# A change to a kernel

A Trainium2 kernel in Tile for eight cores. Each change is traced through the code before it is run; then its result is given, and at the end why.

## The inputs

From the reference program:

~~~python
D_MODEL = 2048
BATCH = 1
SEQ = 128
DEPTH = 2
DEC_BATCH = 1
DEC_SEQ = 256
PAST_LEN = 128
GRID_W = 64
EPS = 1e-6
HEAD_DIM = 128
A_HEADS = D_MODEL // 256
A_KV_HEADS = A_HEADS // 4
A_WIDTH = A_HEADS * HEAD_DIM
KV_WIDTH = A_KV_HEADS * HEAD_DIM
Q_BLOCK = 128
ROPE_THETA = 10000.0
ATTN_SCALE = HEAD_DIM ** -0.5
CHUNK = 128
B_GROUPS = 4
B_WIDTH = D_MODEL // 4
B_GC = B_WIDTH // B_GROUPS
POOL_WINDOWS = (2, 4, 8, 16)
C_GROUPS = 4
C_WIDTH = D_MODEL // 4
C_GC = C_WIDTH // C_GROUPS
N_BRANCH = 3
IN_SPLITS = (A_WIDTH, KV_WIDTH, KV_WIDTH, A_WIDTH, B_WIDTH, B_WIDTH, B_WIDTH, C_WIDTH, C_WIDTH)
IN_COLS = 2 * A_WIDTH + 2 * KV_WIDTH + 3 * B_WIDTH + 2 * C_WIDTH
kernel_name = "hybrid_ctx_prefix_gqa_sgu_pool_step"
_drawn_inputs = setup_float32
def setup_float32(seed: int = 0) -> dict:
    key = jax.random.key(0)
    ks = jax.random.split(key, 32)
    nrm = jax.random.normal
    f32 = jnp.float32
    d = D_MODEL
    return {
        "x_prompt": nrm(ks[0], (BATCH, SEQ, d), f32),
        "x_sample": nrm(ks[1], (DEC_BATCH, DEC_SEQ, d), f32),
        "cache_k": nrm(ks[2], (DEC_BATCH, DEPTH, PAST_LEN, A_KV_HEADS, HEAD_DIM), f32),
        "cache_v": nrm(ks[3], (DEC_BATCH, DEPTH, PAST_LEN, A_KV_HEADS, HEAD_DIM), f32),
        "c": nrm(ks[4], (DEC_BATCH, d), f32),
        "c_ctx": nrm(ks[5], (d,), f32),
        "norm_w": 1.0 + 0.02 * nrm(ks[6], (DEPTH, d), f32),
        "w_ada": 0.5 * d ** -0.5 * nrm(ks[7], (DEPTH, d, 3 * d), f32),
        "b_ada": 0.01 * nrm(ks[8], (DEPTH, 3 * d), f32),
        "w_in": d ** -0.5 * nrm(ks[9], (DEPTH, d, IN_COLS), f32),
        "q_norm_w": 1.0 + 0.02 * nrm(ks[10], (DEPTH, HEAD_DIM), f32),
        "k_norm_w": 1.0 + 0.02 * nrm(ks[11], (DEPTH, HEAD_DIM), f32),
        "sgu_norm_w": 1.0 + 0.02 * nrm(ks[12], (DEPTH, B_WIDTH), f32),
        "w_sgu": CHUNK ** -0.5 * nrm(ks[13], (DEPTH, B_GROUPS, CHUNK, CHUNK), f32),
        "b_sgu": 0.02 * nrm(ks[14], (DEPTH, B_GROUPS, CHUNK), f32),
        "w_pool": C_GC ** -0.5 * nrm(ks[15], (DEPTH, C_GROUPS, C_GC, C_GC), f32),
        "pool_scale": 1.0 + 0.02 * nrm(ks[16], (DEPTH, C_WIDTH), f32),
        "w_br_a": A_WIDTH ** -0.5 * nrm(ks[17], (DEPTH, A_WIDTH, d), f32),
        "w_br_b": B_WIDTH ** -0.5 * nrm(ks[18], (DEPTH, B_WIDTH, d), f32),
        "w_br_c": C_WIDTH ** -0.5 * nrm(ks[19], (DEPTH, C_WIDTH, d), f32),
        "w_merge": d ** -0.5 * nrm(ks[20], (DEPTH, d, N_BRANCH * d), f32),
        "b_merge": 0.01 * nrm(ks[21], (DEPTH, N_BRANCH * d), f32),
        "w_out": d ** -0.5 * nrm(ks[22], (DEPTH, d, d), f32),
        "final_norm_w": 1.0 + 0.02 * nrm(ks[23], (d,), f32),
    }
def setup_float32(seed=0):
    import zlib
    import numpy as np
    out = dict(_drawn_inputs(seed))
    spreads = {}
    factors = {'cache_k': 8.0,
     'cache_v': 7.779,
     'norm_w': 2.845,
     'b_ada': 4.164,
     'q_norm_w': 8.0,
     'k_norm_w': 7.696,
     'sgu_norm_w': 8.0,
     'b_sgu': 8.0,
     'pool_scale': 8.0,
     'b_merge': 8.0,
     'final_norm_w': 8.193}
    for name, (base, spread) in spreads.items():
        noise = np.random.default_rng([zlib.crc32(name.encode()), seed]).standard_normal(out[name].shape)
        drawn = base * np.exp(spread * noise) if base else spread * noise
        out[name] = jnp.asarray(drawn.astype(out[name].dtype))
    for name, factor in factors.items():
        out[name] = (out[name] * factor).astype(out[name].dtype)
    return out
def setup_inputs():
    return {k: jnp.asarray(v).astype(jnp.bfloat16) for k, v in setup_float32(0).items()}
~~~

## The kernel

This version passes the check below. Parts that the changes do not touch are left out, as marked.

~~~python
from contextlib import ExitStack
import ml_dtypes
import numpy as np
import concourse.bass as bass
from concourse import mybir
BF = mybir.dt.bfloat16
F32 = mybir.dt.float32
ALU = mybir.AluOpType
ACT = mybir.ActivationFunctionType
AX = mybir.AxisListType
GROUPS = [list(range(8))]
CORES = ("core_a", "core_b", "hbm")
EPS = 1e-6
SCALE = 128.0 ** -0.5
WINDOWS = (2, 4, 8, 16)
RING = 36
def input_shard_spec():
    return {
        "x_prompt": (None, None, CORES),
        "x_sample": (None, None, CORES),
        "cache_k": (None, None, None, "core_b", None),
        "cache_v": (None, None, None, "core_b", None),
# ... lines 23 to 34 left out
def _pool_matrix(n, w):
    m = np.zeros((n, n), np.float64)
    for t in range(n):
        lo, hi = max(t - w // 2, 0), min(t + w - w // 2, n)
        m[lo:hi, t] = 1.0 / (hi - lo)
        m[t, t] -= 1.0
    return m
# ... lines 42 to 68 left out
class Chain:
    def __init__(self, name, n, seq):
        self.name, self.n, self.seq, self.nt = name, n, seq, n // 128
def kernel(tc, ins, outs):
    with ExitStack() as es:
        _kernel(tc, ins, outs, es)
def _kernel(tc, ins, outs, es):
    nc = tc.nc
    V, A, PE, G, SP = nc.vector, nc.scalar, nc.tensor, nc.gpsimd, nc.sync
    pid = SP.partition_id()
    masks_np, pool_np, rope_np, ident_np = _constants()
    d_masks = nc.inline_tensor(masks_np, name="c_masks")
# ... lines 81 to 84 left out
    PW = es.enter_context(tc.sbuf_pool(name="wts", bufs=1))
    PT = es.enter_context(tc.sbuf_pool(name="work", bufs=2))
    PA = es.enter_context(tc.psum_pool(name="psA", bufs=3))
    PY = es.enter_context(tc.psum_pool(name="psY", bufs=1))
    PM = es.enter_context(tc.psum_pool(name="psM", bufs=2))
    PS = es.enter_context(tc.psum_pool(name="psS", bufs=2))
    S = Chain("S", 256, 0)
    P = Chain("P", 128, 1)
    chains = (S, P)
    def psum(pool, shape, dt, tag):
        return pool.tile(shape, dt, name=f"ps_{tag}", tag=tag)
    for ch in chains:
        n, nt = ch.n, ch.nt
        ch.rx = P1.tile([128, 8, 2, n], BF, name=f"rx{ch.name}")
        ch.rss = [P1.tile([128, 8, nt], F32, name=f"rss{ch.name}{l}") for l in range(3)]
        ch.rkv = P1.tile([128, 8, nt * 130], BF, name=f"rkv{ch.name}")
        ch.rbr = P1.tile([128, 8, 2, n], BF, name=f"rbr{ch.name}")
        ch.rmg = P1.tile([128, 8, 2, n], BF, name=f"rmg{ch.name}")
        ch.x = P1.tile([128, 2, n], F32, name=f"x{ch.name}")
    shared = []
    for ch in chains:
        shared += [ch.rx[:], ch.rkv[:], ch.rbr[:], ch.rmg[:]] + [t[:] for t in ch.rss]
    cc = es.enter_context(tc.collective(replica_groups=GROUPS, shared_outs=shared, sems=24))
    sems = iter(cc.sems)
    es.enter_context(tc.manual_schedule())
    def bcast(recv, send, dims):
        sem = next(sems)
        inc = cc.remote_dma_broadcast_einops(recv, send, remote_sem=sem, repeat=f"R p {dims} -> S p R {dims}")
        cc.wait_inc(sem, inc, acquire=[recv])
    is_bc = pid // 4
    is_c = (pid + 2) // 8
    offX = SP.snap(pid * 256 + is_bc * 2048 + is_c * 512)
    offY = SP.snap(pid * 256 + is_bc * 1024 + is_c * 512 + 1536)
    offW = SP.snap(pid * 128 + is_bc * 1024 + 1024)
    off256 = SP.snap(pid * 256)
    loads = []
    small = []
    def load(src, cols):
        kt = 1024 // cols
        t = PW.tile([128, kt, cols], BF, name="w", tag="w", bufs=RING)
        d = SP.dma_start(out=t[:], in_=src)
        ahead = 4 if len(loads) < 44 else 2
        if len(loads) >= ahead:
            tc.add_manual_dep(d.ins, loads[-ahead].ins.name,
                              mybir.DependencyInfo(mybir.DependencyClass.Sync, mybir.DependencyReason.DATA),
                              reason="leave the DMA queue short for the exchanges")
        loads.append(d)
        if small:
            small.pop(0)()
        return t
    def later(out, src):
        small.append(lambda: SP.dma_start(out=out, in_=src))
    def flush():
        while small:
            small.pop(0)()
    def rows(ap, lo, n):
        return ap[lo:lo + n].rearrange("(k p) c -> p k c", p=128)
    def load_ada(l, i):
        src = ins["w_ada"][l, :, bass.ds(off256 + (2048, 0, 4096)[i], 256)].rearrange("(p k) c -> p k c", k=16)
        return [load(src[:, 4 * q:4 * q + 4, :], 256) for q in range(4)]
    def load_in(l, between=lambda: None):
        w = ins["w_in"][l]
        X, W = [], []
        for q in range(4):
            X.append(load(rows(w[:, bass.ds(offX, 256)], 512 * q, 512), 256))
            if q % 2 == 0:
                W.append(load(rows(w[:, bass.ds(offW, 128)], 512 * q, 1024), 128))
        between()
        Y = [load(rows(w[:, bass.ds(offY, 256)], 512 * q, 512), 256) for q in range(4)]
        return X, W, Y
    def load_merge(l, b):
        w = ins["w_merge"][l][:, bass.ds(off256 + b * 2048, 256)]
        return [load(rows(w, 512 * q, 512), 256) for q in range(4)]
    def load_br(l):
        return ([load(rows(ins["w_br_a"][l], 512 * q, 512), 256) for q in range(2)]
                + [load(rows(ins[nm][l], 0, 512), 256) for nm in ("w_br_b", "w_br_c")])
    def load_out(l):
        return [load(rows(ins["w_out"][l], 512 * q, 512), 256) for q in range(4)]
    class L:
        pass
    ly = [L(), L()]
    vA = P1.tile([16, 128], BF, name="vA")
    vB = P1.tile([32, 128], BF, name="vB")
    V.memset(vA[:], 0.0)
    V.memset(vB[:], 0.0)
    R_NW = 6
    R_BM, R_FN, R_SG, R_PS = 6, 18, 20, 24
    def vec_rows(t, base, nm, l, cols):
        for i in range(3):
            later(t[base + 2 * i:base + 2 * i + 2, :],
                  ins[nm][l, bass.ds(off256 + cols[i], 256)].rearrange("(r q) -> r q", r=2))
    craw = P1.tile([128, 2, 16], BF, name="craw")
    ident = P1.tile([128, 128], BF, name="ident")
    for ch in chains:
        ch.xt = P1.tile([128, ch.nt, 256], BF, name=f"xt{ch.name}")
        A.dma_start(out=ch.xt[:], in_=ins["x_sample" if ch is S else "x_prompt"][0].rearrange("(t p) c -> p t c", p=128))
    A.dma_start(out=craw[:, 0, :], in_=ins["c"].rearrange("o (p k) -> (o p) k", k=16))
    A.dma_start(out=craw[:, 1, :], in_=ins["c_ctx"].rearrange("(p k) -> p k", k=16))
    A.dma_start(out=ident[:], in_=d_ident[:, :])
    vec_rows(vA, 0, "b_ada", 0, (2048, 0, 4096))
    later(vA[R_NW:R_NW + 4, :], ins["norm_w"].rearrange("l (r q) -> (l r) q", r=2))
    ly[0].ada = [load_ada(0, 0), load_ada(0, 1)]
    mk = P1.tile([128, 16], F32, name="mk")
    rope = P1.tile([128, 2, 2, 128], F32, name="rope")
    qkw = P1.tile([128, 2, 2, 128], BF, name="qkw")
    poolm = P1.tile([128, 2, 640], BF, name="poolm")
    M_A, M_B, M_C, ISK, NOTK, NOTB, HA, HB, HC, KV0, KV1, G0, G1 = [mk[:, i:i + 1] for i in range(13)]
    def load_side(l):
        y = ly[l]
        for j, nm in ((0, "q_norm_w"), (1, "k_norm_w")):
            later(qkw[:, l, j, :], ins[nm][l:l + 1, :].partition_broadcast(128))
        if l == 0:
            later(rope[:], d_rope[:, :].rearrange("p (j t d) -> p j t d", j=2, t=2))
        y.ck = P1.tile([128, 128], BF, name=f"ck{l}")
        later(y.ck[:], ins["cache_k"][0, l, :, 0, :])
        y.vs = P1.tile([128, 3, 128], BF, name=f"vs{l}")
        later(y.vs[:, 2, :], ins["cache_v"][0, l, :, 0, :])
        y.ws = P1.tile([128, 2, 128], BF, name=f"ws{l}")
        later(y.ws[:], ins["w_sgu"][l].rearrange("g p q -> p g q"))
        y.wp = P1.tile([128, 2, 128], BF, name=f"wp{l}")
        later(y.wp[:], ins["w_pool"][l].rearrange("g p q -> p g q"))
        y.bs = P1.tile([128, 2, 128], BF, name=f"bs{l}")
        later(y.bs[:], ins["b_sgu"][l:l + 1].rearrange("o g q -> o (g q)").partition_broadcast(128))
        if l == 0:
            later(poolm[:], d_pool[bass.ds(pid, 1), :, :].rearrange("o p (g f) -> p (o g) f", g=2))
    later(mk[:], d_masks[bass.ds(pid, 1), :, :].rearrange("o p f -> p (o f)"))
    load_side(0)
    ly[0].win = load_in(0)
    vec_rows(vB, R_BM, "b_merge", 0, (0, 2048, 4096))
    vec_rows(vB, R_BM + 6, "b_merge", 1, (0, 2048, 4096))
    vec_rows(vB, 0, "b_ada", 1, (2048, 0, 4096))
    later(vB[R_FN:R_FN + 2, :], ins["final_norm_w"].rearrange("(r q) -> r q", r=2))
    later(vB[R_SG:R_SG + 4, :], ins["sgu_norm_w"].rearrange("l (r q) -> (l r) q", r=2))
    later(vB[R_PS:R_PS + 4, :], ins["pool_scale"].rearrange("l (r q) -> (l r) q", r=2))
    load_side(1)
    for l in range(2):
# ... lines 221 to 229 left out
    negh = P1.tile([128, 8], F32, name="negh")
    V.memset(negh[:], -0.5)
    ones = P1.tile([128, 1], BF, name="ones")
    V.memset(ones[:], 1.0)
    def rsqrt(out, in_, scale):
        k = in_.shape[1]
        t = PT.tile([128, k], F32, name="rsq", tag="rsq", bufs=4)
        V.tensor_scalar(out=t[:], in0=in_, scalar1=scale, scalar2=EPS, op0=ALU.mult, op1=ALU.add)
        G.tensor_tensor(out=out, in0=t[:], in1=negh[:, 0:k], op=ALU.pow)
    cvec = P1.tile([128, 16, 2], BF, name="cvec")
    th = PT.tile([128, 2, 16], F32, name="th", tag="th", bufs=1)
    A.activation(th[:], craw[:], ACT.Tanh, scale=0.5)
    cs = PT.tile([128, 2, 16], F32, name="cs", tag="cs", bufs=1)
    V.scalar_tensor_tensor(out=cs[:], in0=th[:], scalar=1.0, in1=craw[:], op0=ALU.add, op1=ALU.mult)
    V.tensor_scalar(out=cvec[:].rearrange("p k s -> p s k"), in0=cs[:], scalar1=0.5, scalar2=None, op0=ALU.mult)
    for ch in chains:
        n, nt = ch.n, ch.nt
        ss = PT.tile([128, nt], F32, name=f"ss{ch.name}", tag=f"ss{ch.name}", bufs=2)
        junk = PT.tile([128, 256], BF, name="junk", tag="junk")
        for t in range(nt):
            A.activation(junk[:], ch.xt[:, t, :], ACT.Square, accum_out=ss[:, t:t + 1])
        bcast(ch.rss[0][:], ss[:], "f")
    for ch in chains:
        n, nt = ch.n, ch.nt
        for ct in range(2):
# ... lines 255 to 258 left out
    identf = P1.tile([128, 128], F32, name="identf")
    V.tensor_copy(identf[:], ident[:])
    vcA = P1.tile([128, 16], F32, name="vcA")
    vcB = P1.tile([128, 32], F32, name="vcB")
    def transpose_vec(dst, src, k):
        ps = psum(PS, [128, k], BF, "s")
        PE.transpose(ps[:], src[:], ident[0:k, 0:k])
        V.tensor_copy(dst[:], ps[:])
    def ada_mm(l, i):
        y = ly[l]
        ps = psum(PS, [128, 2, 2], F32, "s")
        for k in range(16):
            for ct in range(2):
                PE.matmul(ps[:, ct, :], y.ada[i][k // 4][:, k % 4, ct * 128:ct * 128 + 128], cvec[:, k, :],
                          start=(k == 0 and ct == 0), stop=(k == 15), skip_group_check=True)
        b = vcA[:, 2 * i:2 * i + 2] if l == 0 else vcB[:, 2 * i:2 * i + 2]
        return ps, b.unsqueeze(2).to_broadcast([128, 2, 2])
    def modulation(l):
        y = ly[l]
        y.a = P1.tile([128, 2, 2], F32, name=f"moda{l}")
        ps, bias = ada_mm(l, 0)
        V.tensor_tensor(out=y.a[:], in0=ps[:], in1=bias, op=ALU.add)
        V.scalar_tensor_tensor(out=y.a[:], in0=y.a[:], scalar=1.0,
                               in1=vcA[:, R_NW + 2 * l:R_NW + 2 * l + 2].unsqueeze(2).to_broadcast([128, 2, 2]),
                               op0=ALU.add, op1=ALU.mult)
        y.sh = P1.tile([128, 2, 2], F32, name=f"modsh{l}")
        ps, bias = ada_mm(l, 1)
        V.tensor_tensor(out=y.sh[:], in0=ps[:], in1=bias, op=ALU.add)
    def modulation_gate(l):
        y = ly[l]
        y.gate = P1.tile([128, 2, 2], F32, name=f"gate{l}")
        ps, bias = ada_mm(l, 2)
        V.tensor_tensor(out=y.gate[:], in0=ps[:], in1=bias, op=ALU.add)
        V.tensor_scalar(out=y.gate[:], in0=y.gate[:], scalar1=0.5, scalar2=None, op0=ALU.mult)
    mI = {}
    bmh = P1.tile([128, 12], F32, name="bmh")
    def tables_once():
        transpose_vec(vcB, vB, 32)
        gh = P1.tile([128, 2], F32, name="gh")
        V.tensor_scalar(out=gh[:], in0=mk[:, 11:13], scalar1=HB, scalar2=None, op0=ALU.mult)
        G0h, G1h = gh[:, 0:1], gh[:, 1:2]
        for nm, col in (("kv0", KV0), ("kv1", KV1), ("g0", G0h), ("g1", G1h), ("b", M_B)):
            mI[nm] = P1.tile([128, 128], BF, name=f"mI{nm}")
            V.tensor_scalar(out=mI[nm][:], in0=ident[:], scalar1=col, scalar2=None, op0=ALU.mult)
        V.tensor_scalar(out=bmh[:], in0=vcB[:, R_BM:R_BM + 12], scalar1=0.5, scalar2=None, op0=ALU.mult)
    def tables_rope(l):
        y = ly[l]
        y.Cq = P1.tile([128, 2, 128], F32, name=f"Cq{l}")
        y.Sq = P1.tile([128, 2, 128], F32, name=f"Sq{l}")
        y.Ck = P1.tile([128, 2, 128], F32, name=f"Ck{l}")
        y.Sk = P1.tile([128, 2, 128], F32, name=f"Sk{l}")
        y.CkP = P1.tile([128, 128], F32, name=f"CkP{l}")
        qw, kw = qkw[:, l, 0, :], qkw[:, l, 1, :]
        cos, sin = rope[:, 0], rope[:, 1]
        for Ct, St, w in ((y.Ck, y.Sk, kw), (y.Cq, y.Sq, qw)):
            V.tensor_tensor(out=Ct[:], in0=cos, in1=w.unsqueeze(1).to_broadcast([128, 2, 128]), op=ALU.mult)
            wv = w.rearrange("p (a j f) -> p a j f", a=2, j=2)
            for t in range(2):
                sv = sin[:, t].rearrange("p (a j f) -> p a j f", a=2, j=2)
                ov = St[:, t].rearrange("p (a j f) -> p a j f", a=2, j=2)
                for j in range(2):
                    V.tensor_tensor(out=ov[:, :, j, :], in0=sv[:, :, j, :], in1=wv[:, :, 1 - j, :], op=ALU.mult)
        V.tensor_scalar(out=y.Ck[:], in0=y.Ck[:], scalar1=ISK, scalar2=NOTK, op0=ALU.mult, op1=ALU.add)
        V.tensor_scalar(out=y.Sk[:], in0=y.Sk[:], scalar1=ISK, scalar2=None, op0=ALU.mult)
        V.tensor_scalar(out=y.CkP[:], in0=kw, scalar1=ISK, scalar2=NOTK, op0=ALU.mult, op1=ALU.add)
    def tables_mix(l):
        y = ly[l]
        y.kT = {"S": P1.tile([128, 384], BF, name=f"kTS{l}"), "P": P1.tile([128, 128], BF, name=f"kTP{l}")}
        pk = psum(PS, [128, 128], BF, "s")
        PE.transpose(pk[:], y.ck[:], ident[:])
        A.activation(y.kT["S"][:, 256:384], pk[:], ACT.Copy)
        y.M = P1.tile([128, 2, 640], BF, name=f"M{l}")
        V.tensor_copy(y.M[:], poolm[:])
        ps = psum(PS, [128, 2, 128], F32, "s")
        for g in range(2):
            PE.matmul(ps[:, g, :], y.ws[:, g, :], mI["b"][:], start=True, stop=True)
        for lo in (0, 256 + 128, 512):
            V.tensor_tensor(out=y.M[:, :, lo:lo + 128], in0=ps[:], in1=poolm[:, :, lo:lo + 128], op=ALU.add)
        y.W2 = P1.tile([128, 2, 128], BF, name=f"W2{l}")
        V.tensor_scalar(out=y.W2[:], in0=y.wp[:], scalar1=M_C, scalar2=None, op0=ALU.mult)
        V.tensor_tensor(out=y.W2[:], in0=y.W2[:], in1=mI["b"][:].unsqueeze(1).to_broadcast([128, 2, 128]), op=ALU.add)
        y.sc = P1.tile([128, 2], F32, name=f"sc{l}")
        V.tensor_scalar(out=y.sc[:], in0=vcB[:, R_SG + 2 * l:R_SG + 2 * l + 2], scalar1=M_B, scalar2=None, op0=ALU.mult)
        V.scalar_tensor_tensor(out=y.sc[:], in0=vcB[:, R_PS + 2 * l:R_PS + 2 * l + 2], scalar=M_C, in1=y.sc[:],
                               op0=ALU.mult, op1=ALU.add)
        V.tensor_scalar(out=y.bs[:], in0=y.bs[:], scalar1=M_B, scalar2=None, op0=ALU.mult)
    def norm_r(l, ch):
        n, nt = ch.n, ch.nt
        tot = PT.tile([128, nt], F32, name="tot", tag=f"tot{ch.name}")
        V.tensor_reduce(out=tot[:], in_=ch.rss[l][:].rearrange("p r t -> p t r"), axis=AX.X, op=ALU.add)
        r = PT.tile([128, nt], F32, name="rtok", tag=f"rtok{ch.name}")
        rsqrt(r[:], tot[:], 1.0 / 2048)
        ps = psum(PS, [128, n], F32, "s")
        for t in range(nt):
            PE.matmul(ps[:, t * 128:t * 128 + 128], r[:, t:t + 1].to_broadcast([128, 128]), identf[:], start=True, stop=True)
        return ps
    def norm_first(ch, ps):
        ch.xr = PT.tile([128, 2, ch.n], F32, name="xr", tag=f"mm{ch.name}", bufs=2)
        V.tensor_tensor(out=ch.xr[:], in0=ch.x[:], in1=ps[:].unsqueeze(1).to_broadcast([128, 2, ch.n]), op=ALU.mult)
    def apply_first(ch):
        y, q = ly[0], ch.seq
        send = PT.tile([128, 2, ch.n], BF, name=f"xs{ch.name}", tag=f"xs{ch.name}", bufs=1)
        V.tensor_scalar(out=send[:, 0, :], in0=ch.xr[:, 0, :], scalar1=y.a[:, 0, q:q + 1], scalar2=y.sh[:, 0, q:q + 1],
                        op0=ALU.mult, op1=ALU.add)
        A.activation(send[:, 1, :], ch.xr[:, 1, :], ACT.Identity, scale=y.a[:, 1, q:q + 1], bias=y.sh[:, 1, q:q + 1])
        bcast(ch.rx[:], send[:], "i n")
    def norm_h(l, ch):
        n, nt = ch.n, ch.nt
        ps = norm_r(l, ch)
        if l < 2:
            y = ly[l]
            send = PT.tile([128, 2, n], BF, name=f"xs{ch.name}", tag=f"xs{ch.name}", bufs=1)
            for ct in range(2):
                tmp = PT.tile([128, n], F32, name="htmp", tag=f"htmp{ch.name}")
                V.scalar_tensor_tensor(out=tmp[:], in0=ch.x[:, ct, :], scalar=y.a[:, ct, ch.seq:ch.seq + 1], in1=ps[:],
                                       op0=ALU.mult, op1=ALU.mult)
                A.activation(send[:, ct, :], tmp[:], ACT.Identity, bias=y.sh[:, ct, ch.seq:ch.seq + 1])
            bcast(ch.rx[:], send[:], "i n")
            return
        xw = PT.tile([128, 2, n], BF, name=f"xs{ch.name}", tag=f"xs{ch.name}", bufs=1)
        for ct in range(2):
            V.scalar_tensor_tensor(out=xw[:, ct, :], in0=ch.x[:, ct, :], scalar=vcB[:, R_FN + ct:R_FN + ct + 1], in1=ps[:],
                                   op0=ALU.mult, op1=ALU.mult)
        pt = psum(PS, [128, nt, 256], BF, "s")
        for t in range(nt):
            for ct in range(2):
                PE.transpose(pt[:, t, ct * 128:ct * 128 + 128], xw[:, ct, t * 128:t * 128 + 128], ident[:])
        send = PT.tile([128, nt, 256], BF, name=f"xf{ch.name}", tag=f"xf{ch.name}", bufs=1)
        A.activation(send[:], pt[:], ACT.Copy)
        rx = ch.rx[:].rearrange("p r i n -> p r (i n)")
        bcast(rx, send[:].rearrange("p t c -> p (t c)"), "f")
        src = rx.rearrange("p r (t c) -> p r t c", t=nt)
        dst = outs[1] if ch is S else outs[0]
        for t in range(nt):
            SP.dma_start(out=dst[0, t * 128:t * 128 + 128, :].rearrange("p (r c) -> p r c", r=8), in_=src[:, :, t, :])
    def proj_tok(l, ch, k):
        X, W, Y = ly[l].win
        st, sp = k == 0, k == 15
        for t in range(ch.nt):
            ht = ch.rx[:, k // 2, k % 2, t * 128:t * 128 + 128]
            PE.matmul(ch.tok[t][:, 0:256], ht, X[k // 4][:, k % 4, :], start=st, stop=sp, skip_group_check=True)
            PE.matmul(ch.tok[t][:, 256:384], ht, W[k // 8][:, k % 8, :], start=False, stop=sp, skip_group_check=True)
    def proj_y(l, ch, k):
        X, W, Y = ly[l].win
        for ct in range(2):
            PE.matmul(ch.yps[:, ct, :], Y[k // 4][:, k % 4, ct * 128:ct * 128 + 128], ch.rx[:, k // 2, k % 2, :],
                      start=k == 0 and ct == 0, stop=k == 15, skip_group_check=True)
    def proj_start(ch):
        ch.tok = [psum(PA, [128, 384], F32, "a") for _ in range(ch.nt)]
    def post_w(l, ch):
        y, nt = ly[l], ch.nt
        send = PT.tile([128, nt * 130], BF, name="kvs", tag=f"kvs{ch.name}", bufs=1)
        ssv = send[:, nt * 128:].rearrange("p (t j) -> p t j", j=2)
        ch.rq = PT.tile([128, nt, 2], F32, name="rq", tag=f"rq{ch.name}")
        ss = PT.tile([128, nt, 3], F32, name="ss3", tag=f"ss3{ch.name}")
        st = PT.tile([128, nt, 2], F32, name="st3", tag=f"st3{ch.name}")
        for j in (2, 0, 1):
            for t in range(nt):
                junk = PT.tile([128, 128], BF, name="junk2", tag="junk2")
                A.activation(junk[:], ch.tok[t][:, j * 128:j * 128 + 128], ACT.Square, accum_out=ss[:, t, 2:3] if j == 2 else st[:, t, j:j + 1])
        rk = PT.tile([128, nt], F32, name="rk", tag=f"rk{ch.name}")
        rsqrt(rk[:], ss[:, :, 2], 1.0 / 128)
        s2 = PT.tile([128, nt], F32, name="s2", tag=f"s2{ch.name}")
        V.tensor_tensor(out=s2[:], in0=st[:, :, 0], in1=st[:, :, 1], op=ALU.add)
        V.tensor_copy(ssv[:, :, 0], s2[:])
        V.tensor_tensor(out=ssv[:, :, 1], in0=s2[:], in1=ssv[:, :, 0], op=ALU.subtract)
        tmp = []
        if ch is S:
            for t in range(nt):
                ps = ch.tok[t]
                t1 = PT.tile([128, 128], F32, name="t1", tag="t1")
                t2 = PT.tile([128, 128], F32, name="t2", tag="t2")
                V.tensor_tensor(out=t1[:], in0=ps[:, 256:384], in1=y.Ck[:, t], op=ALU.mult)
                sw = ps[:, 256:384].rearrange("p (a j f) -> p a j f", a=2, j=2)
                so = t2[:].rearrange("p (a j f) -> p a j f", a=2, j=2)
                sk = y.Sk[:, t].rearrange("p (a j f) -> p a j f", a=2, j=2)
                for j in range(2):
                    V.tensor_tensor(out=so[:, :, j, :], in0=sw[:, :, 1 - j, :], in1=sk[:, :, j, :], op=ALU.mult)
                V.tensor_tensor(out=t1[:], in0=t1[:], in1=t2[:], op=ALU.add)
                tmp.append(t1)
        rw = PT.tile([128, nt], F32, name="rw", tag=f"rw{ch.name}")
        V.tensor_scalar(out=rw[:], in0=rk[:], scalar1=ISK, scalar2=NOTK, op0=ALU.mult, op1=ALU.add)
        for t in range(nt):
            dst = send[:, t * 128:t * 128 + 128]
            if ch is P:
                V.scalar_tensor_tensor(out=dst, in0=ch.tok[t][:, 256:384], scalar=rw[:, t:t + 1], in1=y.CkP[:], op0=ALU.mult, op1=ALU.mult)
            else:
                V.tensor_scalar(out=dst, in0=tmp[t][:], scalar1=rw[:, t:t + 1], scalar2=None, op0=ALU.mult)
        bcast(ch.rkv[:], send[:], "f")
        rsqrt(ch.rq[:].rearrange("p t j -> p (t j)"), st[:].rearrange("p t j -> p (t j)"), 1.0 / 128)
        ch.rqs = PT.tile([128, nt, 2], F32, name="rqs", tag=f"rqs{ch.name}")
        V.tensor_scalar(out=ch.rqs[:], in0=ch.rq[:], scalar1=SCALE, scalar2=None, op0=ALU.mult)
        ch.z = PT.tile([128, nt, 256], BF, name="z", tag=f"z{ch.name}", bufs=1)
        ch.qT = PT.tile([128, 2, ch.n], BF, name="qT", tag=f"qT{ch.name}", bufs=1)
    def post_q(l, ch, t):
        y, ps = ly[l], ch.tok[t]
        A.activation(ch.z[:, t, :], ps[:, 0:256], ACT.Copy)
        qb = PT.tile([128, 2, 128], BF, name="qb", tag="qb")
        u1 = PT.tile([128, 2, 128], F32, name="u1", tag="u1", bufs=1)
        u2 = PT.tile([128, 2, 128], F32, name="u2", tag="u2", bufs=1)
        for h in range(2):
            r = ch.rqs[:, t, h:h + 1]
            pq = ps[:, h * 128:h * 128 + 128]
            if ch is P:
                V.scalar_tensor_tensor(out=qb[:, h], in0=pq, scalar=r, in1=qkw[:, l, 0, :], op0=ALU.mult, op1=ALU.mult)
                continue
            V.scalar_tensor_tensor(out=u1[:, h], in0=pq, scalar=r, in1=y.Cq[:, t], op0=ALU.mult, op1=ALU.mult)
            sw = pq.rearrange("p (a j f) -> p a j f", a=2, j=2)
            so = u2[:, h].rearrange("p (a j f) -> p a j f", a=2, j=2)
            sq = y.Sq[:, t].rearrange("p (a j f) -> p a j f", a=2, j=2)
            for j in range(2):
                V.scalar_tensor_tensor(out=so[:, :, j, :], in0=sw[:, :, 1 - j, :], scalar=r, in1=sq[:, :, j, :],
                                       op0=ALU.mult, op1=ALU.mult)
        if ch is S:
            V.tensor_tensor(out=qb[:], in0=u1[:], in1=u2[:], op=ALU.add)
        return qb
    def post_qT(ch, t, qb):
        pt = psum(PS, [128, 2, 128], BF, "s")
        for h in range(2):
            PE.transpose(pt[:, h, :], qb[:, h, :], ident[:])
        A.activation(ch.qT[:, :, t * 128:t * 128 + 128], pt[:], ACT.Copy)
    def post_y(ch):
        n = ch.n
        ty = PT.tile([128, 2, n], F32, name="ty", tag=f"ty{ch.name}", bufs=1)
        A.activation(ty[:], ch.yps[:], ACT.Tanh, scale=0.5)
        ch.sy = PT.tile([128, 2, n], BF, name="sy", tag=f"sy{ch.name}", bufs=1)
        V.scalar_tensor_tensor(out=ch.sy[:], in0=ty[:], scalar=1.0, in1=ch.yps[:], op0=ALU.add, op1=ALU.mult)
        ch.ya = PT.tile([128, 2, n], BF, name="ya", tag=f"ya{ch.name}", bufs=1)
        V.tensor_scalar(out=ch.ya[:], in0=ch.sy[:], scalar1=HA, scalar2=None, op0=ALU.mult)
    filler = []
    def fill(n):
        for _ in range(n):
            if filler:
                filler.pop(0)()
    def queue_merge(l, ch, pieces):
        y, n = ly[l], ch.n
        ch.tg = PT.tile([128, 3, 2, n], F32, name="tg", tag=f"tg{ch.name}", bufs=1)
        box, out = {}, []
        def piece(b, ct, q):
            if ct == 0 and q == 0:
                box[b] = psum(PM, [128, 2, n], F32, "m")
            ps = box[b]
            step = 16 // pieces
            for k in range(q * step, q * step + step):
                PE.matmul(ps[:, ct, :], y.wm[b][k // 4][:, k % 4, ct * 128:ct * 128 + 128], ch.rx[:, k // 2, k % 2, :],
                          start=(k == 0), stop=(k == 15))
            if q == pieces - 1 and ct == 1:
                for c in range(2):
                    A.activation(ch.tg[:, b, c, :], ps[:, c, :], ACT.Tanh, scale=0.5,
                                 bias=bmh[:, l * 6 + b * 2 + c:l * 6 + b * 2 + c + 1])
        for b in range(3):
            for ct in range(2):
                for q in range(pieces):
                    out.append(lambda b=b, ct=ct, q=q: piece(b, ct, q))
        return out
    def queue_proj(l, ch, post):
        def piece(i):
            if i == 0:
                proj_start(ch)
            if i == 4:
                post()
                ch.yps = psum(PY, [128, 2, ch.n], F32, "y")
            for k in range(4 * (i % 4), 4 * (i % 4) + 4):
                (proj_tok if i < 4 else proj_y)(l, ch, k)
        return [lambda i=i: piece(i) for i in range(8)]
    def attn_start(l, ch):
        y, n, nt = ly[l], ch.n, ch.nt
        ch.rk = rk = ch.rkv[:, :, 0:nt * 128].rearrange("p r (t d) -> p r t d", t=nt)
        ch.kT = kT = y.kT[ch.name]
        ch.nk = kT.shape[1] // 128
        pk = psum(PS, [128, n], F32, "s")
        for t in range(nt):
            PE.matmul(pk[:, t * 128:t * 128 + 128], rk[:, 0, t, :], mI["kv0"][:], start=True, stop=False)
            PE.matmul(pk[:, t * 128:t * 128 + 128], rk[:, 1, t, :], mI["kv1"][:], start=False, stop=True)
        A.activation(kT[:, 0:n], pk[:], ACT.Copy)
        rs = ch.rkv[:, 4:6, nt * 128:].rearrange("p r (t j) -> p t r j", j=2)
        sv = PT.tile([128, nt], F32, name="sv", tag=f"sv{ch.name}")
        V.tensor_reduce(out=sv[:], in_=rs, axis=AX.XY, op=ALU.add)
        ch.rv = PT.tile([128, nt], F32, name="rv", tag=f"rv{ch.name}")
        rsqrt(ch.rv[:], sv[:], 1.0 / 512)
        ch.pu = pu = psum(PS, [128, 2, n], F32, "s")
        for g in range(2):
            for t in range(nt):
                o = pu[:, g, t * 128:t * 128 + 128]
                PE.matmul(o, rk[:, 4 + g, t, :], mI["g0"][:], start=True, stop=False)
                PE.matmul(o, rk[:, 6 + g, t, :], mI["g1"][:], start=False, stop=True)
        ch.vs = vs = y.vs if ch is S else PT.tile([128, 1, 128], BF, name="vP", tag="vP")
        G.tensor_scalar(out=vs[:, 0:nt, :], in0=rk[:, 2], scalar1=KV0, scalar2=None, op0=ALU.mult)
        vt = PT.tile([128, nt, 128], BF, name="vt", tag=f"vt{ch.name}", bufs=1)
        G.tensor_scalar(out=vt[:], in0=rk[:, 3], scalar1=KV1, scalar2=None, op0=ALU.mult)
        G.tensor_tensor(out=vs[:, 0:nt, :], in0=vs[:, 0:nt, :], in1=vt[:], op=ALU.add)
        ch.pT = PT.tile([128, ch.nk, 2, n], BF, name="pT", tag=f"pT{ch.name}", bufs=1)
        ch.units = [(t, h) for t in range(nt) for h in range(2)]
        ch.prob, ch.stat = {}, {}
    def score(ch, u):
        t, h = u
        T = ch.nk * 128
        sc = psum(PA, [128, T], F32, "a")
        PE.matmul(sc[:], ch.qT[:, h, t * 128:t * 128 + 128], ch.kT[:], start=True, stop=True)
        mx = PT.tile([128, 3], F32, name="mx", tag="mx", bufs=4)
        V.tensor_reduce(out=mx[:, 0:1], in_=sc[:], axis=AX.X, op=ALU.max, negate=True)
        p = PT.tile([128, T], BF, name="p", tag=f"p{ch.name}", bufs=4 if ch is S else 2)
        A.activation(p[:], sc[:], ACT.Exp, bias=mx[:, 0:1], accum_out=mx[:, 2:3])
        ch.prob[u], ch.stat[u] = p, mx
    def scale_p(ch, u):
        p, mx = ch.prob[u], ch.stat[u]
        V.reciprocal(mx[:, 1:2], mx[:, 2:3])
        V.tensor_scalar(out=p[:], in0=p[:], scalar1=mx[:, 1:2], scalar2=None, op0=ALU.mult)
    def turn(ch, u, eng):
        t, h = u
        p = ch.prob[u]
        pt = psum(PS, [128, ch.nk, 128], BF, "s")
        for j in range(ch.nk):
            PE.transpose(pt[:, j, :], p[:, j * 128:j * 128 + 128], ident[:])
        if eng is A:
            A.activation(ch.pT[:, :, h, t * 128:t * 128 + 128], pt[:], ACT.Copy)
        else:
            V.tensor_copy(ch.pT[:, :, h, t * 128:t * 128 + 128], pt[:])
    def mix_start(l, ch):
        y, n, nt = ly[l], ch.n, ch.nt
        V.tensor_scalar(out=ch.rv[:], in0=ch.rv[:], scalar1=M_B, scalar2=NOTB, op0=ALU.mult, op1=ALU.add)
        for t in range(nt):
            V.tensor_scalar(out=ch.z[:, t, :], in0=ch.z[:, t, :], scalar1=ch.rv[:, t:t + 1], scalar2=None, op0=ALU.mult)
        ch.ue = PT.tile([128, 2, n], BF, name="ue", tag=f"ue{ch.name}", bufs=1)
        V.scalar_tensor_tensor(out=ch.ue[:], in0=ch.pu[:], scalar=HC, in1=ch.sy[:], op0=ALU.add, op1=ALU.mult)
    def mix_mid(l, ch):
        y, n, nt = ly[l], ch.n, ch.nt
        pd = psum(PS, [128, 2, n], F32, "s")
        for g in range(2):
            for t in range(nt):
                m = y.M[:, g, t * 256:t * 256 + 256] if ch is S else y.M[:, g, 512:640]
                PE.matmul(pd[:, g, :], ch.z[:, t, g * 128:g * 128 + 128], m, start=(t == 0), stop=(t == nt - 1))
        ch.dT = PT.tile([128, 2, n], BF, name="dT", tag=f"dT{ch.name}", bufs=1)
        A.activation(ch.dT[:], pd[:], ACT.Copy)
    def mix_end(l, ch):
        y, n, nt = ly[l], ch.n, ch.nt
        po = psum(PS, [128, 2, n], F32, "s")
        for g in range(2):
            PE.matmul(po[:, g, :], y.W2[:, g, :], ch.dT[:, g, :], start=True, stop=True)
        ch.bo = bo = PT.tile([128, 2, n], BF, name="bo", tag=f"bo{ch.name}", bufs=1)
        for g in range(2):
            V.scalar_tensor_tensor(out=bo[:, g, :].rearrange("p (t q) -> p t q", t=nt),
                                   in0=po[:, g, :].rearrange("p (t q) -> p t q", t=nt), scalar=y.sc[:, g:g + 1],
                                   in1=y.bs[:, g, :].unsqueeze(1).to_broadcast([128, nt, 128]), op0=ALU.mult, op1=ALU.add)
    def attn_end(l, ch):
        n = ch.n
        V.tensor_tensor(out=ch.bo[:], in0=ch.bo[:], in1=ch.ue[:], op=ALU.mult)
        at = psum(PM, [128, 2, n], F32, "m")
        for j in range(ch.nk):
            PE.matmul(at[:], ch.vs[:, j, :], ch.pT[:, j], start=(j == 0), stop=(j == ch.nk - 1))
        V.tensor_tensor(out=ch.ya[:], in0=at[:], in1=ch.ya[:], op=ALU.mult)
        V.tensor_tensor(out=ch.bo[:], in0=ch.bo[:], in1=ch.ya[:], op=ALU.add)
        bcast(ch.rbr[:], ch.bo[:], "i n")
    def branches(l, ch):
        y, n = ly[l], ch.n
        acc = None
        for b, (lo, hi) in enumerate(((0, 8), (8, 12), (12, 16))):
            ps = psum(PM, [128, 2, n], F32, "m")
            for ct in range(2):
                for k in range(lo, hi):
                    PE.matmul(ps[:, ct, :], y.wbr[k // 4][:, k % 4, ct * 128:ct * 128 + 128], ch.rbr[:, k // 2, k % 2, :],
                              start=(k == lo), stop=(k == hi - 1))
            m = PT.tile([128, 2, n], F32, name="mm", tag=f"mm{ch.name}", bufs=2)
            V.scalar_tensor_tensor(out=m[:], in0=ch.tg[:, b], scalar=1.0, in1=ps[:], op0=ALU.add, op1=ALU.mult)
            if acc is not None:
                dst = m if b == 1 else PT.tile([128, 2, n], BF, name="mgs", tag=f"mgs{ch.name}", bufs=1)
                V.tensor_tensor(out=dst[:], in0=m[:], in1=acc[:], op=ALU.add)
                m = dst
            acc = m
        bcast(ch.rmg[:], acc[:], "i n")
    def out_proj(l, ch):
        y, n, nt = ly[l], ch.n, ch.nt
        ps = psum(PM, [128, 2, n], F32, "m")
        sq = PT.tile([128, 2, n], BF, name="sq", tag=f"sq{ch.name}", bufs=1)
        for ct in range(2):
            for k in range(16):
                PE.matmul(ps[:, ct, :], y.wo[k // 4][:, k % 4, ct * 128:ct * 128 + 128], ch.rmg[:, k // 2, k % 2, :],
                          start=(k == 0), stop=(k == 15))
        for ct in range(2):
            V.scalar_tensor_tensor(out=ch.x[:, ct, :], in0=ps[:, ct, :], scalar=y.gate[:, ct, ch.seq:ch.seq + 1],
                                   in1=ch.x[:, ct, :], op0=ALU.mult, op1=ALU.add)
            A.activation(sq[:, ct], ch.x[:, ct], ACT.Square)
        ch.sq = sq
    def row_sums(l, ch):
        nt = ch.nt
        pss = psum(PS, [128, nt], F32, "s")
        for t in range(nt):
            for ct in range(2):
                PE.matmul(pss[:, t:t + 1], ch.sq[:, ct, t * 128:t * 128 + 128], ones[:], start=(ct == 0), stop=(ct == 1))
        ss = PT.tile([128, nt], F32, name=f"ss{ch.name}", tag=f"ss{ch.name}", bufs=2)
        V.tensor_copy(ss[:], pss[:])
        bcast(ch.rss[l + 1][:], ss[:], "f")
    first = [norm_r(0, ch) for ch in chains]
    for ch, ps in zip(chains, first):
        norm_first(ch, ps)
    transpose_vec(vcA, vA, 16)
    modulation(0)
    for ch in chains:
        apply_first(ch)
    for l in range(2):
        u = [(t, h) for t in range(2) for h in range(2)]
        proj_start(S)
        for k in range(16):
            if l == 0 and k == 12:
                tables_once()
                tables_rope(0)
                tables_mix(0)
            proj_tok(l, S, k)
        post_w(l, S)
        if l == 1:
            out_proj(0, P)
        S.yps = psum(PY, [128, 2, S.n], F32, "y")
        for k in range(16):
            if l == 1 and k == 8:
                row_sums(0, P)
            proj_y(l, S, k)
        ms = queue_merge(l, S, 2)
        filler.extend(ms[:7] + queue_proj(l, P, lambda: post_w(l, P)) + ms[7:])
        qS = [post_q(l, S, t) for t in range(2)]
        if l == 1:
            fill(1)
            norm_h(1, P)
        post_y(S)
        fill(4 - l)
        for t in range(2):
            post_qT(S, t, qS[t])
        fill(1)
        attn_start(l, S)
        fill(1)
        score(S, u[0])
        score(S, u[1])
        mix_start(l, S)
        fill(1)
        score(S, u[2])
        score(S, u[3])
        mix_mid(l, S)
        scale_p(S, u[0])
        scale_p(S, u[1])
        fill(2)
        turn(S, u[0], V)
        turn(S, u[1], A)
        mix_end(l, S)
        scale_p(S, u[2])
        scale_p(S, u[3])
        fill(2)
        turn(S, u[2], V)
        turn(S, u[3], A)
        fill(2)
        attn_end(l, S)
        fill(2)
        qP = post_q(l, P, 0)
        post_y(P)
        if l == 0:
            tables_rope(1)
        fill(99)
        post_qT(P, 0, qP)
        modulation_gate(l)
        attn_start(l, P)
        score(P, u[0])
        score(P, u[1])
        branches(l, S)
        mix_start(l, P)
        scale_p(P, u[0])
        scale_p(P, u[1])
        filler.extend(queue_merge(l, P, 1))
        fill(1)
        mix_mid(l, P)
        turn(P, u[0], V)
        turn(P, u[1], A)
        fill(1)
        mix_end(l, P)
        attn_end(l, P)
        kv = P1.tile([128, 4, 128], BF, name=f"kvout{l}")
        A.activation(kv[:], P.rkv[:, 0:4, 0:128], ACT.Copy)
        for j in range(2):
            SP.dma_start(out=outs[2 + j][0, l, :, :, :], in_=kv[:, 2 * j:2 * j + 2, :])
        if l == 1:
            fill(99)
        fill(1)
        out_proj(l, S)
        fill(1)
        row_sums(l, S)
        if l == 0:
            tables_mix(1)
            fill(99)
            modulation(1)
        norm_h(l + 1, S)
        branches(l, P)
    out_proj(1, P)
    row_sums(1, P)
    norm_h(2, P)
~~~

## The check

Each version is built for the chip and then run in the instruction-level simulator with its race detector on. The run must end, and the outputs must be finite and agree with the reference within bounds. A version can fail by a data race, a semaphore race, a deadlock, NaN or inf, wrong values, a read of memory that it has not written, or a refusal by the build. The simulator fills memory that was never written with NaN and refuses most reads of bytes that still belong to an earlier tile. Tile gives a tile its slot at its first write; tiles of one tag take their slots in the order in which the code first writes them, while other ready work may be reordered; a deadlock over slots is found when the kernel is built.

## Change 1, to the kernel above

~~~diff
--- before.py
+++ after.py
@@ -119,16 +119,21 @@
     off256 = SP.snap(pid * 256)
     loads = []
     small = []
+    hold = {}
+    def wait_for(a, b):
+        tc.add_manual_dep(a.ins, b.ins.name,
+                          mybir.DependencyInfo(mybir.DependencyClass.Sync, mybir.DependencyReason.DATA),
+                          reason="leave the DMA queue short for the exchanges")
     def load(src, cols):
         kt = 1024 // cols
         t = PW.tile([128, kt, cols], BF, name="w", tag="w", bufs=RING)
         d = SP.dma_start(out=t[:], in_=src)
         ahead = 4 if len(loads) < 44 else 2
         if len(loads) >= ahead:
-            tc.add_manual_dep(d.ins, loads[-ahead].ins.name,
-                              mybir.DependencyInfo(mybir.DependencyClass.Sync, mybir.DependencyReason.DATA),
-                              reason="leave the DMA queue short for the exchanges")
+            wait_for(d, loads[-ahead])
         loads.append(d)
+        for i in hold.pop(len(loads), ()):
+            wait_for(d, i)
         if small:
             small.pop(0)()
         return t
@@ -169,10 +174,10 @@
     V.memset(vB[:], 0.0)
     R_NW = 6
     R_BM, R_FN, R_SG, R_PS = 6, 18, 20, 24
-    def vec_rows(t, base, nm, l, cols):
-        for i in range(3):
-            later(t[base + 2 * i:base + 2 * i + 2, :],
-                  ins[nm][l, bass.ds(off256 + cols[i], 256)].rearrange("(r q) -> r q", r=2))
+    def vec_rows(t, base, src, n):
+        later(t[base:base + 2 * n, :].rearrange("(b r) q -> b r q", r=2),
+              src[:, bass.ds(off256, 256)].rearrange("b (r q) -> b r q", r=2))
+    PART = (1, 0, 2)
     craw = P1.tile([128, 2, 16], BF, name="craw")
     ident = P1.tile([128, 128], BF, name="ident")
     for ch in chains:
@@ -181,7 +186,7 @@
     A.dma_start(out=craw[:, 0, :], in_=ins["c"].rearrange("o (p k) -> (o p) k", k=16))
     A.dma_start(out=craw[:, 1, :], in_=ins["c_ctx"].rearrange("(p k) -> p k", k=16))
     A.dma_start(out=ident[:], in_=d_ident[:, :])
-    vec_rows(vA, 0, "b_ada", 0, (2048, 0, 4096))
+    vec_rows(vA, 0, ins["b_ada"][0].rearrange("(b c) -> b c", b=3), 3)
     later(vA[R_NW:R_NW + 4, :], ins["norm_w"].rearrange("l (r q) -> (l r) q", r=2))
     ly[0].ada = [load_ada(0, 0), load_ada(0, 1)]
     mk = P1.tile([128, 16], F32, name="mk")
@@ -210,9 +215,8 @@
     later(mk[:], d_masks[bass.ds(pid, 1), :, :].rearrange("o p f -> p (o f)"))
     load_side(0)
     ly[0].win = load_in(0)
-    vec_rows(vB, R_BM, "b_merge", 0, (0, 2048, 4096))
-    vec_rows(vB, R_BM + 6, "b_merge", 1, (0, 2048, 4096))
-    vec_rows(vB, 0, "b_ada", 1, (2048, 0, 4096))
+    vec_rows(vB, R_BM, ins["b_merge"].rearrange("l (b c) -> (l b) c", b=3), 6)
+    vec_rows(vB, 0, ins["b_ada"][1].rearrange("(b c) -> b c", b=3), 3)
     later(vB[R_FN:R_FN + 2, :], ins["final_norm_w"].rearrange("(r q) -> r q", r=2))
     later(vB[R_SG:R_SG + 4, :], ins["sgu_norm_w"].rearrange("l (r q) -> (l r) q", r=2))
     later(vB[R_PS:R_PS + 4, :], ins["pool_scale"].rearrange("l (r q) -> (l r) q", r=2))
@@ -271,7 +275,7 @@
             for ct in range(2):
                 PE.matmul(ps[:, ct, :], y.ada[i][k // 4][:, k % 4, ct * 128:ct * 128 + 128], cvec[:, k, :],
                           start=(k == 0 and ct == 0), stop=(k == 15), skip_group_check=True)
-        b = vcA[:, 2 * i:2 * i + 2] if l == 0 else vcB[:, 2 * i:2 * i + 2]
+        b = (vcA if l == 0 else vcB)[:, 2 * PART[i]:2 * PART[i] + 2]
         return ps, b.unsqueeze(2).to_broadcast([128, 2, 2])
     def modulation(l):
         y = ly[l]
@@ -294,13 +298,14 @@
     bmh = P1.tile([128, 12], F32, name="bmh")
     def tables_once():
         transpose_vec(vcB, vB, 32)
+        V.tensor_scalar(out=bmh[:], in0=vcB[:, R_BM:R_BM + 12], scalar1=0.5, scalar2=None, op0=ALU.mult)
+    def tables_masks():
         gh = P1.tile([128, 2], F32, name="gh")
         V.tensor_scalar(out=gh[:], in0=mk[:, 11:13], scalar1=HB, scalar2=None, op0=ALU.mult)
         G0h, G1h = gh[:, 0:1], gh[:, 1:2]
         for nm, col in (("kv0", KV0), ("kv1", KV1), ("g0", G0h), ("g1", G1h), ("b", M_B)):
             mI[nm] = P1.tile([128, 128], BF, name=f"mI{nm}")
             V.tensor_scalar(out=mI[nm][:], in0=ident[:], scalar1=col, scalar2=None, op0=ALU.mult)
-        V.tensor_scalar(out=bmh[:], in0=vcB[:, R_BM:R_BM + 12], scalar1=0.5, scalar2=None, op0=ALU.mult)
     def tables_rope(l):
         y = ly[l]
         y.Cq = P1.tile([128, 2, 128], F32, name=f"Cq{l}")
@@ -342,12 +347,16 @@
         V.scalar_tensor_tensor(out=y.sc[:], in0=vcB[:, R_PS + 2 * l:R_PS + 2 * l + 2], scalar=M_C, in1=y.sc[:],
                                op0=ALU.mult, op1=ALU.add)
         V.tensor_scalar(out=y.bs[:], in0=y.bs[:], scalar1=M_B, scalar2=None, op0=ALU.mult)
-    def norm_r(l, ch):
-        n, nt = ch.n, ch.nt
+    def row_rms(l, ch):
+        nt = ch.nt
         tot = PT.tile([128, nt], F32, name="tot", tag=f"tot{ch.name}")
         V.tensor_reduce(out=tot[:], in_=ch.rss[l][:].rearrange("p r t -> p t r"), axis=AX.X, op=ALU.add)
         r = PT.tile([128, nt], F32, name="rtok", tag=f"rtok{ch.name}")
         rsqrt(r[:], tot[:], 1.0 / 2048)
+        return r
+    def norm_r(l, ch):
+        n, nt = ch.n, ch.nt
+        r = row_rms(l, ch)
         ps = psum(PS, [128, n], F32, "s")
         for t in range(nt):
             PE.matmul(ps[:, t * 128:t * 128 + 128], r[:, t:t + 1].to_broadcast([128, 128]), identf[:], start=True, stop=True)
@@ -358,14 +367,17 @@
     def apply_first(ch):
         y, q = ly[0], ch.seq
         send = PT.tile([128, 2, ch.n], BF, name=f"xs{ch.name}", tag=f"xs{ch.name}", bufs=1)
-        V.tensor_scalar(out=send[:, 0, :], in0=ch.xr[:, 0, :], scalar1=y.a[:, 0, q:q + 1], scalar2=y.sh[:, 0, q:q + 1],
+        d = V.tensor_scalar(out=send[:, 0, :], in0=ch.xr[:, 0, :], scalar1=y.a[:, 0, q:q + 1], scalar2=y.sh[:, 0, q:q + 1],
                         op0=ALU.mult, op1=ALU.add)
         A.activation(send[:, 1, :], ch.xr[:, 1, :], ACT.Identity, scale=y.a[:, 1, q:q + 1], bias=y.sh[:, 1, q:q + 1])
+        if ch is P:
+            wait_for(d, loads[13])
         bcast(ch.rx[:], send[:], "i n")
+        return d
     def norm_h(l, ch):
         n, nt = ch.n, ch.nt
         ps = norm_r(l, ch)
-        if l < 2:
+        if True:
             y = ly[l]
             send = PT.tile([128, 2, n], BF, name=f"xs{ch.name}", tag=f"xs{ch.name}", bufs=1)
             for ct in range(2):
@@ -374,23 +386,35 @@
                                        op0=ALU.mult, op1=ALU.mult)
                 A.activation(send[:, ct, :], tmp[:], ACT.Identity, bias=y.sh[:, ct, ch.seq:ch.seq + 1])
             bcast(ch.rx[:], send[:], "i n")
-            return
+    def final_send(ch):
+        n, nt = ch.n, ch.nt
         xw = PT.tile([128, 2, n], BF, name=f"xs{ch.name}", tag=f"xs{ch.name}", bufs=1)
         for ct in range(2):
-            V.scalar_tensor_tensor(out=xw[:, ct, :], in0=ch.x[:, ct, :], scalar=vcB[:, R_FN + ct:R_FN + ct + 1], in1=ps[:],
-                                   op0=ALU.mult, op1=ALU.mult)
+            V.tensor_scalar(out=xw[:, ct, :], in0=ch.x[:, ct, :], scalar1=vcB[:, R_FN + ct:R_FN + ct + 1], scalar2=None,
+                            op0=ALU.mult)
         pt = psum(PS, [128, nt, 256], BF, "s")
         for t in range(nt):
             for ct in range(2):
                 PE.transpose(pt[:, t, ct * 128:ct * 128 + 128], xw[:, ct, t * 128:t * 128 + 128], ident[:])
         send = PT.tile([128, nt, 256], BF, name=f"xf{ch.name}", tag=f"xf{ch.name}", bufs=1)
         A.activation(send[:], pt[:], ACT.Copy)
-        rx = ch.rx[:].rearrange("p r i n -> p r (i n)")
-        bcast(rx, send[:].rearrange("p t c -> p (t c)"), "f")
-        src = rx.rearrange("p r (t c) -> p r t c", t=nt)
+        ch.rf = ch.rx[:].rearrange("p r i n -> p r (i n)")
+        bcast(ch.rf, send[:].rearrange("p t c -> p (t c)"), "f")
+    def final_store(ch):
+        n, nt = ch.n, ch.nt
+        r = row_rms(2, ch)
+        src = ch.rf.rearrange("p r (t c) -> p r t c", t=nt)
         dst = outs[1] if ch is S else outs[0]
         for t in range(nt):
-            SP.dma_start(out=dst[0, t * 128:t * 128 + 128, :].rearrange("p (r c) -> p r c", r=8), in_=src[:, :, t, :])
+            for half in range(2):
+                o = PW.tile([128, 4, 256], BF, name="w", tag="w", bufs=RING)
+                i = src[:, 4 * half:4 * half + 4, t, :]
+                if half == 0:
+                    V.tensor_scalar(out=o[:], in0=i, scalar1=r[:, t:t + 1], scalar2=None, op0=ALU.mult)
+                else:
+                    A.activation(o[:], i, ACT.Copy, scale=r[:, t:t + 1])
+                SP.dma_start(out=dst[0, t * 128:t * 128 + 128, half * 1024:half * 1024 + 1024].rearrange("p (r c) -> p r c", r=4),
+                             in_=o[:])
     def proj_tok(l, ch, k):
         X, W, Y = ly[l].win
         st, sp = k == 0, k == 15
@@ -653,16 +677,16 @@
         norm_first(ch, ps)
     transpose_vec(vcA, vA, 16)
     modulation(0)
-    for ch in chains:
-        apply_first(ch)
+    dS = apply_first(S)
+    wait_for(loads[11], dS)
+    apply_first(P)
     for l in range(2):
         u = [(t, h) for t in range(2) for h in range(2)]
         proj_start(S)
         for k in range(16):
-            if l == 0 and k == 12:
-                tables_once()
+            if l == 0 and k == 14:
+                tables_masks()
                 tables_rope(0)
-                tables_mix(0)
             proj_tok(l, S, k)
         post_w(l, S)
         if l == 1:
@@ -674,14 +698,17 @@
             proj_y(l, S, k)
         ms = queue_merge(l, S, 2)
         filler.extend(ms[:7] + queue_proj(l, P, lambda: post_w(l, P)) + ms[7:])
+        if l == 0:
+            tables_once()
         qS = [post_q(l, S, t) for t in range(2)]
-        if l == 1:
-            fill(1)
-            norm_h(1, P)
         post_y(S)
         fill(4 - l)
         for t in range(2):
             post_qT(S, t, qS[t])
+        if l == 1:
+            norm_h(1, P)
+        else:
+            tables_mix(0)
         fill(1)
         attn_start(l, S)
         fill(1)
@@ -734,16 +761,22 @@
             SP.dma_start(out=outs[2 + j][0, l, :, :, :], in_=kv[:, 2 * j:2 * j + 2, :])
         if l == 1:
             fill(99)
+            branches(1, P)
+            out_proj(1, S)
+            row_sums(1, S)
+            final_send(S)
+            out_proj(1, P)
+            row_sums(1, P)
+            final_send(P)
+            final_store(S)
+            final_store(P)
+            break
         fill(1)
-        out_proj(l, S)
+        out_proj(0, S)
         fill(1)
-        row_sums(l, S)
-        if l == 0:
-            tables_mix(1)
-            fill(99)
-            modulation(1)
-        norm_h(l + 1, S)
-        branches(l, P)
-    out_proj(1, P)
-    row_sums(1, P)
-    norm_h(2, P)
+        row_sums(0, S)
+        tables_mix(1)
+        fill(99)
+        modulation(1)
+        norm_h(1, S)
+        branches(0, P)
~~~

### Trace

1. Hunks in order.
- `load` gains `wait_for` and an empty `hold` dict.
- `vec_rows` becomes one DMA per vector group; `PART=(1, 0, 2)`; the `vec_rows` call sites and the `ada_mm` bias columns follow.
- `tables_once` is split; `tables_masks` builds `gh` and `mI`, and `bmh` stays with `vcB`.
- `norm_r` is split into `row_rms` plus matmul.
- `apply_first` returns its V instruction; P's waits on `loads[13]`, and `loads[11]` waits on S's.
- `norm_h(2)` becomes `final_send` (rx, tag xs, xf, one "s" bank) and `final_store` (tag w, `rss[2]`).
- Layer loop: tables move, `norm_h(1, P)` moves, one `fill(1)` goes.
- Tail: layer 1 finishes inside the loop with `break`.

2. Does the new dependency close a cycle? Loads 0-7 are ada. `load_in(0)` gives 8=X0, 9=W0, 10=X1, 11=X2, 12=W1, 13=X3. `wait_for(loads[11], dS)` holds X2 until S's V write. That write needs `xr`, `y.a` and `y.sh`, hence ada loads 0-7 and vA, whose two small DMAs pop at loads 0 and 1; xt, craw and ident are issued from A. Nothing printed before `dS` on V needs load 11 or later. P's write then waits for load 13, behind load 11 on SP, and `dS` precedes it on V. The chain is dS, load 11, load 13, P's write: no cycle in the printed lines. `hold` is never filled, so `hold.pop(len(loads), ())` yields nothing.

3. Are the vector rows the same? `b_ada[0]` as `[3, 2048]` at `off256` puts part b into rows 2b and 2b+1. Scale needs column 2048, part 1, and `PART[0]` is 1; shift takes 0, gate 2. `b_merge` as `(l b) c` fills rows 6 to 17 as l, b, r, matching `bmh[:, l * 6 + b * 2 + c]`. Values map correctly.

4. A second question on that DMA: the destination `rearrange("(b r) q -> b r q", r=2)` has a non-leading dim that steps one partition. The Trainium skill's DMA page warns that such a pattern builds and runs but mis-addresses, because the DGE takes partitions from dim 0 only. The two leading steps (2 rows by 3, 1 row by 2) fold into one uniform step of 1 row by 6; whether the builder folds them is not printed. This stays possible, and its result would also be wrong bytes.

5. Are the tables written before use? At l=0, k=14, `tables_masks` and `tables_rope(0)` precede `post_w(0, S)`, which reads `y.Ck` and `y.Sk`. `tables_once` precedes the first merge piece, which reads `bmh`. `tables_mix(0)` follows it and precedes `attn_start(0, S)`, which reads `y.kT` and `mI`. Each name is in place.

6. Can `final_send` overwrite rx on a core still reading it? It no longer needs `rss[2]`. It reads `ch.x` after `out_proj(1, ch)`, which needs rmg from all eight cores. Each core sends rmg only after `branches` reads `ch.tg` for all three b, so after all of its merge matmuls on rx. The tensor-engine page says matmuls complete in program order, and the layer's projections on the same rx are due before `branches`; step 9 checks where they fall. For P, `fill(99)` precedes `branches(1, P)`.

7. Final scaling: `r` is `[128, nt]` with tokens on partitions, and the received block is token-major after the transposes, so `scalar1=r[:, t:t + 1]` fits. The o tile is `[128, 4, 256]` bf16, 2048 bytes, the size of a load tile. Six o tiles go into a 36-slot ring at the very end, when earlier weights have had their readers. The column halves 0 and 1024 cover 2048. `ACT.Copy` takes a per-partition scale; the ScalarE page gives ACTIVATE a pointer scale in general. The extra bf16 rounding is a small error.

8. Semaphores: four initial broadcasts (rss, rx per chain) plus ten per layer (rkv, rbr, rmg, rss, rx for two chains) make 24, equal to `sems=24`. No broadcast was dropped or added.

9. Does removing `fill(1)` matter? The filler holds `ms[:7]` (7 pieces), `queue_proj` (8) and `ms[7:]`. `queue_merge(l, S, 2)` makes 3*2*2 = 12, so 5 remain behind. P's projection ends at piece 15. Fills before `qP = post_q(l, P, 0)`:
- l=0: `fill(4 - l)` is 4, then 1 before `attn_start`, 1 after it, 1 after `mix_start`, then 2, 2, 2, 2: 15 in all. All eight projection pieces are traced.
- before the change, l=1: 1 + 3 + 11 = 15.
- after it, l=1: 3 + 11 = 14. The `fill(1)` in front of `norm_h(1, P)` is gone and nothing replaces it.

10. Which piece is missing? Fourteen pieces are the 7 merge pieces and projection pieces i=0 to 6. Piece i=4 runs `post_w` and makes `ch.yps`; pieces 4, 5, 6 run `proj_y` for k=0..11. Piece i=7, k=12..15, is still queued when `post_q(1, P, 0)` and `post_y(P)` are traced. `post_q` reads `tok`, complete after i=3, so it is unharmed. `post_y` reads `ch.yps` in `A.activation(ty[:], ch.yps[:], ACT.Tanh, scale=0.5)` and in `V.scalar_tensor_tensor(out=ch.sy[:], ...)`. Twelve of sixteen k tiles are in it.

11. Could something restore the order? `fill(99)` follows `post_y(P)` and only then runs piece 7, so the dependency tracked between these accesses is read first, write later. It is ordered, so no race. Every byte of yps was written by k=0 with start, so there is no unwritten read and no NaN. `skip_group_check=True` stands on these matmuls, and the PSUM page allows a synchronised read in the middle of a group. No stall arises: piece 7 only waits for the readers. As for step 6, piece 7 is still ahead of `branches(1, P)` on PE, so rx stays safe.

12. How large is the error? At layer 1 on every core, P's `sy` and `ya` come from y lacking a quarter of the 2048-wide contraction. `ya` multiplies the attention result and `ue` carries `sy`, so all three branches of P are gated by the wrong silu. This goes through rbr, rmg and `out_proj(1, P)` into `outs[0]`; with input factors near 8 it is well above rounding.

13. Forecast weighing: the missing piece is certain on every schedule, since it is fixed in the traced program order. It gives finite, wrong prompt output. The partition-split DMA of step 4 is only possible. The load dependencies, rx reuse and semaphores hold as printed. The expected first failure is wrong values.

Verdict before the run: it gives wrong values (chance of passing: 6 in 100).

### Result

The version read memory that it had not written, or went out of bounds.

~~~text
concourse.bass_interp.WorkerFailure: Worker process crashed during simulation: 1 (exit code 1), 2 (exit code 1), 3 (exit code 1), 4 (exit code 1), 6 (exit code 1)
Worker 1 raised ValueError: vA_138: access pattern [[256, 3], [1, 256]] at element offset 0, with 2-byte elements, spans bytes [0, 512) of each partition, counted from the tensor's first byte there, but the tensor's bytes there are [0, 256). On trn2 a run past the end does not wrap into the next partition: it lands on whatever is allocated after the tensor in the same one. Keep the access inside the tensor, or allocate one tensor that covers the whole range
(The other workers' errors are in this exception's `raised`, and on stderr.)
~~~

## Trying a fix

Step 4 found it. In vA's `[[256, 3], [1, 256]]`, 256 elements are two 128-element rows; r and q folded into one run of 512 bytes, past the row's 256. vB's two calls share the form. Step 9's missing `fill` is a separate, still hidden fault, mended too.

~~~diff
--- before.py
+++ after.py
@@ -176,6 +176,6 @@
     R_BM, R_FN, R_SG, R_PS = 6, 18, 20, 24
     def vec_rows(t, base, src, n):
-        later(t[base:base + 2 * n, :].rearrange("(b r) q -> b r q", r=2),
-              src[:, bass.ds(off256, 256)].rearrange("b (r q) -> b r q", r=2))
+        for r in range(2):
+            later(t[base + r * n:base + r * n + n, :], src[:, bass.ds(off256 + r * 128, 128)])
     PART = (1, 0, 2)
     craw = P1.tile([128, 2, 16], BF, name="craw")
@@ -276,5 +276,5 @@
                 PE.matmul(ps[:, ct, :], y.ada[i][k // 4][:, k % 4, ct * 128:ct * 128 + 128], cvec[:, k, :],
                           start=(k == 0 and ct == 0), stop=(k == 15), skip_group_check=True)
-        b = (vcA if l == 0 else vcB)[:, 2 * PART[i]:2 * PART[i] + 2]
+        b = (vcA if l == 0 else vcB)[:, 0:6].rearrange("p (r b) -> p r b", b=3)[:, :, PART[i]]
         return ps, b.unsqueeze(2).to_broadcast([128, 2, 2])
     def modulation(l):
@@ -530,5 +530,5 @@
                 for c in range(2):
                     A.activation(ch.tg[:, b, c, :], ps[:, c, :], ACT.Tanh, scale=0.5,
-                                 bias=bmh[:, l * 6 + b * 2 + c:l * 6 + b * 2 + c + 1])
+                                 bias=bmh[:, c * 6 + l * 3 + b:c * 6 + l * 3 + b + 1])
         for b in range(3):
             for ct in range(2):
@@ -703,5 +703,5 @@
         qS = [post_q(l, S, t) for t in range(2)]
         post_y(S)
-        fill(4 - l)
+        fill(4)
         for t in range(2):
             post_qT(S, t, qS[t])
~~~

Each half now fills n whole rows stepping one partition, 256 bytes each. Rows become r-major, so `ada_mm` takes columns `PART[i]` and `PART[i] + 3`, and the merge bias takes `c * 6 + l * 3 + b`. The six vector DMAs replace twelve of the starting kernel. `fill(4)` restores 15 pieces before `post_y(P)`. Remaining risks are the strided bias view, the held load 11 against left-out lines, and the new tail; none shows a fault in the printed code. Chance of passing: 82 in 100.

The patched version passed the check.

The run confirms the pair of edits: the vector DMAs stay inside their rows, and the outputs agree; the patched version was not run on a chip. It is a cure, not a quieter check. It gives up one DMA per vector group: six stand where the change had three and the starting kernel twelve. `fill(4)` also takes back the change's one-piece cut at l=1. No run tested that hunk alone, so the shortage it mends rests on the count.

## Why change 1 failed

The deciding rule comes from the message and from the Trainium skill's DMA page: in the SBUF-side pattern of a DMA only dim 0 reaches other partitions, and every later step runs on inside the same one. Before the change each DMA wrote two consecutive rows, `t[base + 2 * i:base + 2 * i + 2, :]`, so dim 0 alone stepped the partitions.

A chip would be harmed. The same page reports such patterns measured on trn2: they run and land in unrelated SBUF bytes. Here the r=1 rows would also keep the memset zeros.

The trace in hindsight. Step 4 reached the right line and cited the right rule, then softened it. It claimed the leading dims "fold into one uniform step of 1 row by 6; whether the builder folds them is not printed" and left the fault "possible". The other fold, of r with q, went unchecked, and so did its length against `vA`'s row: that makes an access past the tile rather than wrong values. Step 3's "Values map correctly" tested only the row arithmetic, assuming the write lands in those rows. Step 13 therefore ranked the DMA too low, although it is issued at the first load, long before layer 1.

Steps 9 and 10 hold on recount: 7 + 8 = 15 pieces are needed, and 3 + 11 = 14 are run at l=1. That fault is separate, and the access error came before it could show. No run shows it alone; the patched version does not have it, because `fill(4)` restores 15.

Two details elsewhere are inexact, though their conclusions stand. Step 5 has the first merge piece read `bmh`, but the read sits under `if q == pieces - 1 and ct == 1`, so with `pieces` at 2 it is the fourth piece. Step 11 says every byte of yps was written by k=0 with start, but `start=k == 0 and ct == 0` is false for ct=1; that half is written because the ct=0 start cleared the bits of the whole bank, so its first matmul overwrites.

To carry over. When several row DMAs are merged through a view that splits an SBUF tile's partition axis, write out the step and count of each dim and compare the run inside one partition with the tile's row bytes. Only dim 0 reaches other partitions, except in a destination walked through a DGE shape register, where later dims may step partitions too.
